# A change to a kernel

A Trainium2 kernel in raw Bass. Each change is traced through the code before it is run; then its result is given, and at the end why.

## The inputs

From the reference program:

~~~python
D_MODEL = 1024
BATCH = 1
SEQ = 256
DEPTH = 2
HEAD_DIM = 64
HEADS_PER_GROUP = 4
GROUP_WIDTH = HEADS_PER_GROUP * HEAD_DIM
N_MIXERS = 4
D_MIX = N_MIXERS * GROUP_WIDTH
MLA_Q_RANK = 192
MLA_KV_RANK = 128
MLA_NOPE_DIM = HEAD_DIM
MLA_ROPE_DIM = 32
MLA_V_DIM = HEAD_DIM
ROPE_THETA = 10000.0
Q_BLOCK = 128
MOBA_BLOCK = 256
MOBA_TOPK = 3
MOBA_Q_CHUNK = 32
CONV_WIDTH = 31
NUM_BUCKETS = 32
MAX_DISTANCE = 1024
NORM_EPS = 1e-6
COLS_MLA = MLA_Q_RANK + MLA_KV_RANK + MLA_ROPE_DIM
COLS_SB = 3 * GROUP_WIDTH
COLS_MOBA = 3 * GROUP_WIDTH
COLS_CONV = 2 * GROUP_WIDTH
COLS_GATE = D_MIX
D_IN_PROJ = COLS_MLA + COLS_SB + COLS_MOBA + COLS_CONV + COLS_GATE
SPLITS = [COLS_MLA, COLS_MLA + COLS_SB, COLS_MLA + COLS_SB + COLS_MOBA,
          COLS_MLA + COLS_SB + COLS_MOBA + COLS_CONV]
CHUNK = 64
N_MIXERS_2 = 2
GLA_HEADS = 4
GLA_DK = D_MODEL // 2
GLA_DV = D_MODEL
GLA_DK_HEAD = GLA_DK // GLA_HEADS
GLA_DV_HEAD = GLA_DV // GLA_HEADS
GLA_GATE_RANK = 16
MAX_REL = 128
def setup_inputs(seed=0):
    out = dict(first_inputs(seed))
    for name, value in second_inputs(seed + 1).items():
        if name != "x":
            out[name + "_2"] = value
    return out
def setup_inputs(seed=0):
    import zlib
    import numpy as np
    out = dict(_drawn_inputs(seed))
    spreads = {}
    factors = {'mla_q_norm_g': 5.222,
     'mla_kv_norm_g': 2.984,
     'conv_ln_b': 3.386,
     'gla_b_gk_2': 7.111,
     'gla_g_norm_2': 23.59,
     'att_b_in_2': 7.52,
     'att_rel_bias_2': 5.903}
    for name, (base, spread) in spreads.items():
        noise = np.random.default_rng([zlib.crc32(name.encode()), seed]).standard_normal(out[name].shape)
        drawn = base * np.exp(spread * noise) if base else spread * noise
        out[name] = __import__('jax').numpy.asarray(drawn.astype(out[name].dtype))
    for name, factor in factors.items():
        out[name] = (out[name] * factor).astype(out[name].dtype)
    return out
~~~

## The kernel

This version passes the check below. Parts that the changes do not touch are left out, as marked.

~~~python
from contextlib import ExitStack
import math
import concourse.bass as bass
from concourse import mybir
import numpy as np
F32 = mybir.dt.float32
U32 = mybir.dt.uint32
I32 = mybir.dt.int32
ALU = mybir.AluOpType
ACT = mybir.ActivationFunctionType
P = 128
S = 256
NT = S // P
D = 1024
KC = D // P
DEPTH = 2
# ... lines 17 to 21 left out
MLA_IN = QR + KVR + RD
# ... lines 23 to 25 left out
GW = H * HD
# ... lines 27 to 29 left out
UNIT = 2048
SLOTS = 6
# ... lines 32 to 50 left out
GLA = 512
# ... lines 52 to 60 left out
NG = 16 + AG
N_GLA = DEPTH * U1
# ... lines 63 to 65 left out
SEVEN = GROUPS - 1
GW_AT = [w + w // 2 for w in range(12)] + [NG - 4 + w for w in range(4)]
GA_AT = [3 * a + 2 for a in range(6)] + [18 + a for a in range(AG - 6)]
ADA_1 = [N_GLA + n for n in GA_AT] + [N_FF0 + 3 + 3 * g for g in range(SEVEN - 1)] + [N_FF0 + 2 + 3 * (SEVEN - 1)]
# ... lines 70 to 74 left out
        self.sem, self.per = sem, per
    def at(self, layer, k):
        return layer * self.per + k if self.per else k
class Chain:
    def __init__(self, eng, sem):
        self.eng, self.sem, self.n = eng, sem, 0
    def do(self, ins):
        ins.then_inc(self.sem, 1)
        self.n += 1
    def pass_waits(self):
        self.eng.sem_inc(self.sem, 1)
        self.n += 1
    def sync(self, back=0):
        self.eng.wait_ge(self.sem, self.n - back)
def build(nc, x, units, cols, small, post_g, consts, onehot, rel_bias, ccol, crow_in, colb_in, ada_rows,
          ln_rows, low_in, gk_in, att_line, v_row, out):
    with ExitStack() as ctx:
        def sb(name, shape, dt=F32):
            return ctx.enter_context(nc.sbuf_tensor(name, shape, dt))
        def sem(name):
            return ctx.enter_context(nc.semaphore(name))
# ... lines 96 to 99 left out
        G, A = bank[:4], bank[4:]
# ... lines 101 to 108 left out
        raw = sb("raw", [P, SLOTS, UNIT])
        xt = sb("xt", [P, NT, D])
        xs = sb("xs", [P, NT, D])
        hT = sb("hT", [P, KC, S])
        gateT = sb("gateT", [P, KC, S])
# ... lines 114 to 154 left out
        arena = sb("arena", [P, ARENA])
# ... lines 156 to 198 left out
        ytmp = view2(NT, D)
# ... lines 200 to 202 left out
        state = view3(3, H, S)
        la, las = (state[:, i].rearrange("p h s -> p (h s)").rearrange("p (t d) -> p t d", t=NT) for i in range(2))
        cum = state[:, 2]
        epos, eneg, eend = view3(H, S), view3(H, S), view3(H, S)
        qf, qb, kf, kb, ke = (view3(H, S) for _ in range(5))
        ken = view3(NT, H, P)
        vg = yT.rearrange("p k s -> p (k s)").rearrange("p (t d) -> p t d", t=NT)
# ... lines 210 to 219 left out
        tsum = view4(4, 4, P)
# ... lines 221 to 226 left out
        used = [sem(f"used{i}") for i in range(SLOTS)]
# ... lines 228 to 232 left out
        act_step, dve_step = sem("act_step"), sem("dve_step")
        ones_ready, rr_psum, rr_ready, cact_ready = sem("ones_ready"), sem("rr_psum"), sem("rr_ready"), sem("cact_ready")
        crow_landed, crow_tanh = sem("crow_landed"), sem("crow_tanh")
        x_new = event("x_new", 2)
# ... lines 237 to 280 left out
        y_part, eps_ready = sem("y_part"), sem("eps_ready")
        var_ready, root_ready = event("var_ready", NT), event("root_ready", NT)
        us_act, us_dve = event("us_act", 3 * KC // 2), event("us_dve", KC // 2)
# ... lines 284 to 290 stand in the diff
            "og_psum", "og_sq", "og_ready", "ogp_ready", "yg_ready"))
        relu_ready, hid_ready = event("relu_ready", 3), event("hid_ready", GROUPS + 1)
        hsum_ready, wsum_ready, seven_ready = event("hsum_ready", SEVEN), event("wsum_ready", SEVEN), event("seven_ready", 1)
        up_half, prod_ready = event("up_half", SEVEN - 1), event("prod_ready", 2 * (SEVEN - 1))
        tsum_ready, usum_ready = event("tsum_ready", 1), event("usum_ready", SEVEN - 1)
# ... lines 296 to 298 left out
        wsum_last = gateT[:].rearrange("p a b -> p (a b)").rearrange("p (i n) -> p i n", i=4)
        usum = [b[:].rearrange("p a b -> p (a b)").rearrange("p (i k n) -> p i k n", i=4, k=4) for b in (ytmp, gateT)]
        SB = G + A[1:4]
        OUT_PARTS = ((0, slice(0, D)), (1, slice(0, 512)), (1, slice(512, D)))
# ... lines 303 to 308 stand in the diff
            eng.wait_ge(used[n % SLOTS], turns + n // SLOTS + 1)
        def wait_output(eng, l, t):
            if t == 0:
# ... lines 312 to 317 left out
        def _(sp):
# ... lines 319 to 322 left out
            for s in range(SLOTS):
                sp.dma_start(raw[:, s, :], units[s, :, :]).then_inc(landed[s], 16)
# ... lines 325 to 328 left out
            with sp.Fori(1, N_UNITS // SLOTS) as i:
                for s in range(SLOTS):
                    sp.wait_ge(used[s], i)
                    sp.dma_start(raw[:, s, :], units[i * SLOTS + s, :, :]).then_inc(landed[s], 16)
            for i, (t, c) in enumerate(OUT_PARTS):
                sp.wait_ge(xu_ready.sem, xu_ready.at(3, i + 1))
                sp.dma_start(out[0, t * P:(t + 1) * P, c], xt[:, t, c]).then_inc(y_out, 16)
# ... lines 336 to 341 stand in the diff
            pool.memset(relb[:], 1.0).then_inc(ones_ready, 1)
            for l in range(DEPTH):
                pool.dma_start(pre[:, l, :], cols[l, :, C_PRE:C_PRE + KC]).then_inc(pre_in, 16)
            def layer_vectors(l):
                if l > 0:
                    pool.wait_ge(x_new.sem, x_new.at(l, 2))
                pool.dma_start(col[:], cols[l, :, :]).then_inc(layer_in.sem, 16)
                pool.dma_start(sm[:], small[l, :, :]).then_inc(layer_in.sem, 16)
                pool.dma_start(gb[:], post_g[l, :, :].to_broadcast([P, D])).then_inc(layer_in.sem, 16)
# ... lines 351 to 354 left out
            pool.dma_start(crow[:], crow_in.to_broadcast([P, D])).then_inc(crow_landed, 16)
# ... lines 356 to 364 left out
            for l in range(1, DEPTH):
                layer_vectors(l)
            pool.wait_ge(x_new.sem, 2 * DEPTH + 2)
            pool.dma_start(gate_row[:].rearrange("p r d -> p (r d)"), ada_rows[:, 0:3 * D].to_broadcast([P, 3 * D])).then_inc(row_in, 16)
# ... lines 369 to 374 stand in the diff
            norm_rows(1)
            pool.wait_ge(xn_ready.sem, xn_ready.at(0, 2))
            pool.dma_start(gate_row[:, 0, :], ada_rows[:, 3 * D:].to_broadcast([P, D])).then_inc(row_in, 16)
            pool.dma_start(vrow[:], v_row.to_broadcast([P, D])).then_inc(line2_in, 16)
# ... lines 379 to 401 left out
        def _(act):
# ... lines 403 to 410 left out
            def head_copy(h0, j, banks, again=False):
# ... lines 412 to 415 left out
                act.activation(probsT[:, b, :], banks[b][:, 0:384], ACT.Copy).then_inc(pt_ready.sem, 1)
            act.wait_ge(ccol_in, 16)
            act.activation(cact[:], cact[:], ACT.Silu).then_inc(cact_ready, 1)
            act.preload_act_table_set("sqrt_and_others")
            act.wait_ge(eps_ready, 2)
            def x_square(l, t):
                act.wait_ge(x_new.sem, x_new.at(l, t + 1))
# ... lines 423 to 442 left out
            act.wait_ge(pre_in, 16 * DEPTH)
            layer_input(0, 0)
            for l in range(DEPTH):
# ... lines 446 to 449 left out
                for t in range(NT):
                    act.activation(mu[:, t, :], A[t][:, 0:MLA_IN], ACT.Copy).then_inc(mu_ready.sem, 1)
# ... lines 452 to 465 left out
                act.activation(qkB[:, 0], G[2][:], ACT.Copy, scale=HD_SCALE).then_inc(qk_ready.sem, 1)
                act.wait_ge(cnp_ready.sem, cnp_ready.at(l, 1))
                act.activation(cT[:, 0, :], A[2][:, 0:S], ACT.Copy, scale=col[:, C_QG:C_QG + 1]).then_inc(ct_ready.sem, 1)
                act.activation(cT[:, 2, :], A[2][:, S:2 * S], ACT.Copy, scale=col[:, C_KVG:C_KVG + 1]).then_inc(ct_ready.sem, 1)
# ... lines 470 to 472 left out
                act.activation(qkB[:, 1], G[3][:], ACT.Copy).then_inc(qk_ready.sem, 1)
                act.wait_ge(up_ready.sem, up_ready.at(l, 1))
                for t in range(NT):
                    act.activation(qn[:, t].rearrange("p h d -> p (h d)"), A[t][:, 0:H * QD], ACT.Copy).then_inc(upc_ready.sem, 1)
                act.wait_ge(up_ready.sem, up_ready.at(l, 2))
                for t in range(NT):
                    kv = A[2 + t][:].rearrange("p (h d) -> p h d", h=H)
                    act.activation(kn[:, t, :, 0:HD], kv[:, :, 0:HD], ACT.Copy).then_inc(upc_ready.sem, 1)
                    act.activation(va[:, t], kv[:, :, HD:], ACT.Copy).then_inc(upc_ready.sem, 1)
                wait_used(act, T1 * l, U_V1)
                for t in range(NT):
                    act.activation(vBC[:, t, :], G[t][:], ACT.Copy).then_inc(v_ready.sem, 1)
# ... lines 485 to 493 left out
                act.activation(qkC[:, 0], G[0][:], ACT.Copy, scale=HD_SCALE).then_inc(qk_ready.sem, 1)
                wait_used(act, T1 * l, U_CK)
                act.activation(qkC[:, 1], G[1][:], ACT.Copy).then_inc(qk_ready.sem, 1)
                for i, (dst, h0, b) in enumerate(((qT, 0, A[2]), (qT, 2, A[3]), (kT, 0, A[1]), (kT, 2, A[2]))):
                    act.wait_ge(qkp_ready.sem, qkp_ready.at(l, i + 1))
                    act.activation(dst[0:QD, h0:h0 + 2, :], b[0:QD, :], ACT.Copy).then_inc(qkT_ready.sem, 1)
# ... lines 500 to 547 left out
            def relu_groups(n0, per):
# ... lines 549 to 551 left out
                for g in range(1, SEVEN):
# ... lines 553 to 555 left out
                    act.activation(prod[:, 0:4].rearrange("p i n -> p (i n)"), A[0][:], ACT.Copy).then_inc(prod_ready.sem, 1)
                    wait_used(act, 0, n0 + 1 + step * (g - 1))
                    act.activation(prod[:, 4:7].rearrange("p i n -> p (i n)"), A[0][:, 0:3 * P], ACT.Copy).then_inc(prod_ready.sem, 1)
# ... lines 559 to 569 left out
            act.activation(low[0:16, :], A[1][0:16, 0:S], ACT.Copy).then_inc(low_ready, 1)
# ... lines 571 to 577 left out
            act.wait_ge(cump_ready, 1)
            for g in range(2):
                act.activation(cum[:, 2 * g:2 * g + 2, :], A[g][:], ACT.Copy).then_inc(cum_ready, 1)
            act.wait_ge(cum_ready, 2)
            act.activation(epos[:], cum[:], ACT.Exp).then_inc(decay_ready, 1)
            act.activation(eneg[:], cum[:], ACT.Exp, scale=-1.0).then_inc(decay_ready, 1)
            for h in range(H):
                for c in range(S // CHUNK):
# ... lines 586 to 603 stand in the diff
            for t in range(NT):
                act.wait_ge(og_psum, t + 1)
                for h in range(H):
                    act.activation(ytmp[:, t, h * S:(h + 1) * S], A[2 * t + h // 2][:, (h % 2) * S:(h % 2 + 1) * S],
                                   ACT.Square, accum_out=ss[:, 4 * t + h:4 * t + h + 1]).then_inc(og_sq, 1)
            gates(2)
# ... lines 610 to 642 left out
        def _(dve):
# ... lines 644 to 658 left out
            def row_unit(n, before, i, dst):
                wait_landed(dve, 0, n)
                for c in range(2):
# ... lines 662 to 672 left out
                    else:
                        ins.then_inc(used[n % SLOTS], 1)
            def column_unit(n, dst):
                wait_landed(dve, 0, n)
                ch.pass_waits()
                for c in range(2):
# ... lines 679 to 683 left out
                    else:
                        ins.then_inc(used[n % SLOTS], 1)
# ... lines 686 to 741 left out
            def coefficients(lay):
                wait_used(dve, 0, (U1 + A_AT[A1 - 1], ADA_1[19])[lay])
# ... lines 744 to 761 left out
                dve.sem_inc(coef_ready.sem, 1)
# ... lines 763 to 771 left out
            def x_scale(l, t):
                dve.wait_ge(ss_ready.sem, ss_ready.at(l, t + 1))
                root_of(t, ssx)
                dve.tensor_scalar(xs[:, t, :], xt[:, t, :], rst[:, t:t + 1], None, ALU.mult).then_inc(xs_ready.sem, 1)
            def y_norm(l, t):
# ... lines 777 to 781 left out
                dve.scalar_tensor_tensor(xt[:, t, :], xs[:, t, :], rst[:, t:t + 1], xt[:, t, :], ALU.mult,
                                         ALU.add).then_inc(x_new.sem, 1)
            dve.memset(xg[:, :, 0:TAPS - 1], 0.0).then_inc(x_new.sem, 2)
# ... lines 785 to 787 left out
            dve.wait_ge(pre_in, 16 * DEPTH)
            for l in range(DEPTH):
# ... lines 790 to 812 left out
                for i, op in enumerate((ALU.subtract, ALU.add)):
                    dve.tensor_tensor(kn[:, :, :, HD + 16 * i:HD + 16 * (i + 1)],
                                      tmp[2 * i].unsqueeze(2).to_broadcast([P, NT, H, 16]),
                                      tmp[2 * i + 1].unsqueeze(2).to_broadcast([P, NT, H, 16]), op).then_inc(rope_ready.sem, 1)
# ... lines 817 to 846 left out
                for i in range(3):
# ... lines 848 to 850 left out
                    dve.tensor_tensor(v, v, keep.unsqueeze(1).to_broadcast([P, nh, P]), ALU.mult).then_inc(nl_ready.sem, 1)
# ... lines 852 to 859 left out
                def gate(g):
# ... lines 861 to 863 left out
                    if g < 3:
                        dve.scalar_tensor_tensor(gateT[:, c, :], th[:], 1.0, x, ALU.add, ALU.mult).then_inc(silu_ready.sem, 1)
                    else:
                        ch.do(dve.tensor_scalar(th[:], th[:], 0.5, 0.5, ALU.mult, ALU.add))
                        ch.sync()
                        dve.tensor_tensor(gateT[:, c, :], th[:], x, ALU.mult).then_inc(silu_ready.sem, 1)
# ... lines 870 to 881 left out
                for v in (v0, v1):
                    dve.tensor_tensor(v, v, keep.unsqueeze(1).to_broadcast([P, H, P]), ALU.mult).then_inc(at_ready.sem, 1)
                head_norm(8 * l, 1)
                for j in range(2 * H):
# ... lines 886 to 909 left out
                    if j == 3:
                        inv_root(2 * l + 2, 2)
                        for t in range(NT):
                            dve.tensor_scalar(cnat[:, t, :], G[2][:, t * GW:(t + 1) * GW], bag[:, t, 0:1],
                                              rs[:, t:t + 1], ALU.subtract, ALU.mult).then_inc(cnat_ready.sem, 1)
# ... lines 915 to 940 left out
            def ada_unit_1(n, idx):
                part, i = idx // 4, idx % 4
                if part in (2, 5):
                    row_unit(n, ADA_1[idx - 1], i, ada[:, part // 3 * D:(part // 3 + 1) * D])
                else:
                    m = (0, 1, 3, 4).index(part)
                    column_unit(n, acc[:, 1, m * KC + 2 * i:m * KC + 2 * i + 2])
# ... lines 948 to 1019 left out
            def x_piece(s, i):
# ... lines 1021 to 1024 left out
                if i < 2:
                    ch.do(dve.tensor_tensor(xt[:, t, :], xs[:, t, :], ln_row[:, 0, :], ALU.mult))
# ... lines 1027 to 1033 left out
                        ins.then_inc(xu_ready.sem, 1)
            def x_rows(s):
                for i in range(4):
                    x_piece(s, i)
# ... lines 1038 to 1044 stand in the diff
                ch.do(dve.tensor_tensor(tsum[:, 0], b[0][1], b[0][0], ALU.subtract))
                ch.do(dve.tensor_tensor(tsum[:, 2], b[1][1], b[0][1], ALU.subtract))
# ... lines 1047 to 1053 stand in the diff
                u = usum[g % 2]
                wait_landed(dve, 0, n)
                ch.do(dve.tensor_tensor(u[:, 0], a[1][0], a[1][1], ALU.add))
                ch.do(dve.tensor_tensor(u[:, 2], a[0][0], a[1][0], ALU.subtract))
                ch.sync(1)
                ch.do(dve.tensor_tensor(u[:, 1], u[:, 0], a[0][0], ALU.subtract))
                ch.sync()
                dve.tensor_tensor(u[:, 3], a[0][1], u[:, 1], ALU.subtract).then_inc(usum_ready.sem, 1)
            def up_half_sums(s, g):
                dve.wait_ge(prod_ready.sem, prod_ready.at(s // 2, 2 * g - 1))
                ch.do(dve.tensor_tensor(csum[:, 0:5:4], prod[:, 0:1].to_broadcast([P, 2, P]), prod[:, 1:3], ALU.add))
# ... lines 1065 to 1067 left out
            def up_rest_sums(s, g):
                dve.wait_ge(prod_ready.sem, prod_ready.at(s // 2, 2 * g))
                ch.do(dve.tensor_tensor(csum[:, 6], csum[:, 4], prod[:, 5], ALU.add))
                ch.do(dve.tensor_tensor(csum[:, 2:4], csum[:, 5:6].to_broadcast([P, 2, P]), prod[:, 4:6], ALU.add))
# ... lines 1072 to 1077 left out
            def hidden_sums(s, g, k):
# ... lines 1079 to 1085 left out
                dve.tensor_tensor(hsum[:, k, 3], a[0][1], hsum[:, k, 1], ALU.subtract).then_inc(hsum_ready.sem, 1)
            def weight_sums(n, w=wsum):
# ... lines 1088 to 1094 left out
                dve.tensor_tensor(w[:, 3], w[:, 1], b[1][0], ALU.subtract).then_inc(wsum_ready.sem, 1)
            def seven_sums(last):
# ... lines 1097 to 1104 left out
                dve.sem_inc(bank_free.sem, 1)
# ... lines 1106 to 1109 left out
                ch.do(dve.tensor_tensor(c[1][0], c[1][0], p[3], ALU.subtract))
                ch.sync(2)
                dve.tensor_tensor(c[0][1], c[0][1], p[2], ALU.add).then_inc(seven_ready.sem, 1)
            def half_residual(s, h):
                lay, g = s // 2, s % 2
                c = slice(h * 512, (h + 1) * 512)
                dve.wait_ge(seven_ready.sem, seven_ready.at(lay, 1))
                for t in range(NT):
                    ch.do(dve.tensor_tensor(ytmp[:, t, c], ytmp[:, t, c], gate_row[:, GATE_ROW[lay, g], c], ALU.mult))
                for t in range(NT):
                    ch.sync(1)
                    ch.do(dve.scalar_tensor_tensor(xt[:, t, c], xt[:, t, c], ALPHA, ytmp[:, t, c], ALU.mult, ALU.add))
# ... lines 1122 to 1128 stand in the diff
                    up_half_sums(s, g + 1)
                    weight_sums(n0 + 2 + step * g)
                    up_rest_sums(s, g + 1)
                    hidden_sums(s, g + 1, (g + 1) % 3)
# ... lines 1133 to 1139 left out
                    if per == 9:
                        ada_unit_1(ADA_1[AG + g], AG + g)
                if per == 9:
                    ada_unit_1(ADA_1[AG + SEVEN - 1], AG + SEVEN - 1)
                    coefficients(1)
                dve.wait_ge(gate_used.sem, gate_used.at(lay, 2))
                dve.wait_ge(xu_ready.sem, xu_ready.at(s - 1, 1))
                seven_sums(n)
                k = SEVEN % 3
                for c in range(2):
# ... lines 1150 to 1175 stand in the diff
                for i, m in enumerate((lower, upper)):
                    if i:
                        dve.wait_ge(att_ready, 2 * t + 1)
                    dve.copy_predicated(att[:, :, t, :], m.unsqueeze(1).to_broadcast([P, H, P]),
                                        A[2 * t + i][:].rearrange("p (h q) -> p h q", h=H)).then_inc(att_ready, 1)
            for c, (b0, b1) in ((1, G[2:4]), (2, G[0:2])):
# ... lines 1182 to 1186 left out
                for h in range(H):
                    e = (c + 1) * CHUNK - 1
                    dve.scalar_tensor_tensor(state[:, c, h, :], state[:, c - 1, h, :], epos[:, h, e:e + 1],
                                             (b0, b1)[h // 2][:, (h % 2) * S:(h % 2 + 1) * S], ALU.mult,
                                             ALU.add).then_inc(st_ready, 1)
            for a in (4, 5):
                ada_unit_1(ADA_1[a], a)
# ... lines 1194 to 1200 left out
            for q in range(4):
                dve.wait_ge(ogp_ready, q + 1)
                for i in range(2):
                    c = 2 * q + i
                    dve.scalar_tensor_tensor(yT[:, c, :], G[q][:, i * S:(i + 1) * S], colb[:, B_GN + c:B_GN + c + 1],
                                             gateT[:, c, :], ALU.mult, ALU.mult).then_inc(yg_ready, 1)
# ... lines 1207 to 1257 left out
        def _(pe):
            def unit_t(turns, n, act_t, b):
                s = n % SLOTS
                wait_landed(pe, turns, n)
                for c in range(2):
                    for k in range(KC):
                        mm = pe.matmul(b[:, c * S:(c + 1) * S], raw[:, s, k * 256 + c * P:k * 256 + (c + 1) * P],
                                       act_t[:, k, :], start=(k == 0), stop=(k == KC - 1))
                mm.then_inc(used[s], 1)
            def unit_n(turns, n, act_t, banks, half, width=512):
                s = n % SLOTS
                wait_landed(pe, turns, n)
                for t in range(NT):
                    for k in range(4):
                        mm = pe.matmul(banks[t][:, 0:width], act_t[:, 4 * half + k, t * P:(t + 1) * P],
                                       raw[:, s, k * 512:k * 512 + width],
                                       start=(half == 0 and k == 0), stop=(half == 1 and k == 3))
                mm.then_inc(used[s], 1)
# ... lines 1276 to 1305 left out
            def first_units(l, t):
                for half, u in enumerate((U_MLA0, U_MLA1)):
                    wait_landed(pe, T1 * l, u)
                    for k in range(4):
                        if t == 1 and half == 1:
                            pe.wait_ge(ht_dve.sem, ht_dve.at(l, k + 1))
                        else:
                            pe.wait_ge(ht_act.sem, ht_act.at(l, 8 * t + 4 * half + k + 1))
# ... lines 1314 to 1316 left out
                    if t == NT - 1:
                        mm.then_inc(used[u % SLOTS], 1)
            def last_units(l):
                for u in (U_O2, U_O3):
                    wait_landed(pe, T1 * l, u)
                for t in range(NT):
                    for i, u in enumerate((U_O2, U_O3)):
# ... lines 1324 to 1326 left out
                        if t == 1:
                            mm.then_inc(used[u % SLOTS], 1)
# ... lines 1329 to 1471 left out
            def modulation(lay):
                wait_used(pe, 0, (U1 + A_AT[3], ADA_1[23])[lay])
# ... lines 1474 to 1491 left out
            def unit_tile(s, n, b, t, after=0):
# ... lines 1493 to 1501 left out
                if t == NT - 1:
                    mm.then_inc(used[n % SLOTS], 1)
            def seven_products(s, n, g, part=None, stop=False, wsum=wsum):
# ... lines 1505 to 1507 left out
                def product(i, x, y):
                    return pe.matmul(SB[i][:], x, y, start=False, stop=stop)
# ... lines 1510 to 1514 left out
                if part != 0:
# ... lines 1516 to 1521 left out
                    product(3, a[1][1], wsum[:, 3]).then_inc(used[n % SLOTS], 1)
            def up_products(s, n, g, part):
# ... lines 1524 to 1526 left out
                def product(i, x, y):
                    for k in range(4):
                        mm = pe.matmul(A[0][:, i * P:(i + 1) * P], x(k), y(k), start=k == 0, stop=k == 3)
                    return mm
# ... lines 1531 to 1536 left out
                elif part == "half":
                    pe.wait_ge(tsum_ready.sem, tsum_ready.at(lay, 1))
                    pe.wait_ge(usum_ready.sem, usum_ready.at(lay, g))
                    product(2, lambda k: u[:, 1, k], lambda k: tsum[:, 1, k])
                    product(3, lambda k: u[:, 2, k], lambda k: tsum[:, 2, k]).then_inc(up_half.sem, 1)
                else:
# ... lines 1543 to 1545 left out
                    product(2, lambda k: u[:, 3, k], lambda k: hT[:, 4 + k, P:S]).then_inc(used[n % SLOTS], 1)
            def last_group(s, n):
# ... lines 1548 to 1550 left out
                for c in range(2):
# ... lines 1552 to 1556 left out
                    mm.then_inc((last_up.sem, used[n % SLOTS])[c], 1)
# ... lines 1558 to 1568 left out
                mm.then_inc(used[n % SLOTS], 1)
            def net(s, n0, per):
# ... lines 1571 to 1576 left out
                for b in SB:
                    if b is A[3]:
                        up_products(s, n0 + 1, 1, "half")
                        pe.wait_ge(relu_ready.sem, relu_ready.at(s // 2, 1))
                    pe.matmul(b[:], zeros[:, 0:P], zeros[:], start=True, stop=False)
                for g in range(SEVEN - 1):
                    n = n0 + 1 + step * g
                    if g > 0:
                        up_products(s, n, g + 1, "first tile")
                        up_products(s, n, g + 1, "half")
                    seven_products(s, n + 1, g, 0)
                    up_products(s, n, g + 1, "rest")
                    seven_products(s, n + 1, g, 1)
# ... lines 1590 to 1595 stand in the diff
                for w in range(2):
                    unit_tile(0, N_GLA + GW_AT[w], G[w], t, 3 + 4 * w if t == 0 else 0)
                if t == 0:
                    modulation(0)
            pe.wait_ge(gla_in, 32)
            for k in range(KC):
                wait_tile(0, 1, k)
                mm = pe.matmul(A[1][0:16, 0:S], wlow[:, k, :], hT[:, k, :], start=(k == 0), stop=(k == KC - 1))
            mm.then_inc(lowp_ready, 1)
            pe.wait_ge(low_ready, 1)
            pe.wait_ge(gate_used.sem, 2)
# ... lines 1607 to 1644 stand in the diff
                    mm = pe.matmul(b[h // 2][:, (h % 2) * S:(h % 2 + 1) * S], ken[r, c // 2, h, :],
                                   vg[r, c // 2, h * S:(h + 1) * S], start=True, stop=True)
                mm.then_inc(stp_ready, 1)
            pe.wait_ge(st0_ready, 2)
            for t in range(NT):
# ... lines 1650 to 1652 left out
                for h in range(H):
                    o = A[2 * t + h // 2][:, (h % 2) * S:(h % 2 + 1) * S]
                    if t > 0:
                        pe.matmul(o, att[:, h, t, :], vg[:, t, h * S:(h + 1) * S], start=True, stop=False)
                    for c in range(2 * t, 2 * t + 2):
                        r = slice(CHUNK * (c % 2), CHUNK * (c % 2) + CHUNK)
                        if t == 0:
                            mm = pe.matmul(o[r, :], att[:, h, t, r], vg[:, t, h * S:(h + 1) * S], start=True, stop=c == 0)
                        if c > 0:
                            mm = pe.matmul(o[r, :], qf[:, h, c * CHUNK:(c + 1) * CHUNK], state[:, c - 1, h, :],
                                           start=False, stop=True)
                mm.then_inc(og_psum, 1)
            for g in range(2, 4):
                unit_t(0, N_GLA + GW_AT[8 + g], hT, G[g])
            pe.wait_ge(og_ready, 8)
            for q in range(4):
                if q == 2:
                    pe.wait_ge(gate_ready, 4)
# ... lines 1671 to 1681 left out
            for t in range(NT):
                for h in range(2):
# ... lines 1684 to 1688 left out
                    else:
                        mm.then_inc(used[(n + h) % SLOTS], 1)
# ... lines 1691 to 1693 left out
            def value_tile(qd, t):
# ... lines 1695 to 1699 left out
                if t == NT - 1:
                    mm.then_inc(used[n % SLOTS], 1)
# ... lines 1702 to 1722 left out
            def four_heads(qd, more=True):
# ... lines 1724 to 1748 left out
                else:
# ... lines 1750 to 1758 left out
                    out_part(N_ATT + 13, G[3], 1, 0, 4, start=True).then_inc(used[(N_ATT + 13) % SLOTS], 1)
                    out_part(N_ATT + 14, G[1], 1, 6, 8, stop=True).then_inc(used[(N_ATT + 14) % SLOTS], 1)
                    out_part(N_ATT + 15, G[3], 1, 4, 8, stop=True).then_inc(used[(N_ATT + 15) % SLOTS], 1)
# ... lines 1762 to 1805 left out
def t_unit(w, c0):
    return w[:, c0:c0 + 256].reshape(KC, P, 256).transpose(1, 0, 2).reshape(P, UNIT)
def n_unit(w, c0, half, width=512):
    u = np.zeros((P, 4, 512), w.dtype)
    u[:, :, :width] = w[half * 512:(half + 1) * 512, c0:c0 + width].reshape(4, P, width).transpose(1, 0, 2)
    return u.reshape(P, UNIT)
# ... lines 1812 to 1820 left out
def lay_out(i):
# ... lines 1822 to 1825 left out
    g0 = cv0 + 2 * GW
    cols, small = [], []
    for l in range(DEPTH):
        w, wo = i["w_in"][l], i["w_out"][l]
        v = np.concatenate([w[:, sb0 + 2 * GW:mo0], w[:, mo0 + 2 * GW:cv0]], 1)
        ws = [n_unit(w, 0, 0, MLA_IN), n_unit(w, 0, 1, MLA_IN), t_unit(w, cv0), t_unit(w, cv0 + GW)]
        ws += [t_unit(w, sb0), t_unit(w, sb0 + GW), n_unit(v, 0, 0), n_unit(v, 0, 1)]
        ws += [t_unit(w, mo0), t_unit(w, mo0 + GW)]
        ws += [t_unit(w, g0 + 256 * g) for g in range(4)]
        ws += [n_unit(wo, 512 * c, half) for half in range(2) for c in range(2)]
        layer = [None] * U1
        for n, u in zip(W_AT, ws):
            layer[n] = u
        for a, n in enumerate(A_AT):
# ... lines 1840 to 1842 left out
        cols.append(np.concatenate([
# ... lines 1844 to 1849 left out
        small.append(np.concatenate([
            uq.reshape(2, P, H * QD).transpose(1, 0, 2).reshape(P, 768), i["mla_w_ukv"][l],
            i["conv_pw_w"][l].reshape(2, P, GW).transpose(1, 0, 2).reshape(P, 512)], 1))
    ada1 = [ada_unit(i["w_ada_2"][1], a) if a // 4 in (2, 5) else ada_columns(i["w_ada_2"][1], a // 4, a % 4)
# ... lines 1854 to 1861 stand in the diff
        part[n] = u
    units += part
    for l in range(DEPTH):
        w1, w2 = i["ff_w1_2"][l], i["ff_w2_2"][l]
        f1 = [t_unit(w1, 256 * g) for g in range(GROUPS)]
        f2 = [w2[256 * g:256 * (g + 1)].reshape(2, P, D).transpose(1, 0, 2).reshape(P, UNIT) for g in range(GROUPS)]
        units.append(f1[0])
        for g in range(1, SEVEN):
            units += [f1[g], f2[g - 1]]
            if l == 0:
                units.append(ada1[AG + g - 1])
        units.append(f2[SEVEN - 1])
        if l == 0:
            units.append(ada1[AG + SEVEN - 1])
        units += [f1[SEVEN], f2[SEVEN]]
        if l == 0:
            w, wo = i["att_w_in_2"][0], i["att_w_out_2"][0]
            for qd in range(H):
                units += [t_unit(w, part * D + GW * qd) for part in range(3)]
            units += [n_unit(wo, 512 * c, half) for half in range(2) for c in range(2)]
    b_ada, b_in = i["b_ada_2"].reshape(DEPTH, 6, D), i["att_b_in_2"][0].reshape(3, D)
    ln_g, ln_b = i["ln_g_2"].reshape(2 * DEPTH, D), i["ln_b_2"].reshape(2 * DEPTH, D)
# ... lines 1884 to 1899 left out
def kernel(**inputs):
# ... lines 1901 to 1904 left out
    args = [nc.dram_tensor(n, a.shape, F32, kind="ExternalInput").ap() for n, a in arrays.items()]
    args.append(nc.dram_tensor("out_dram", (1, S, D), F32, kind="ExternalOutput").ap())
    build(nc, *args)
    return run(nc, [arrays], core_ids=[0]).results[0]["out_dram"]
~~~

## The check

Each version is built for the chip and then run in the instruction-level simulator with its race detector on. The run must end, and the outputs must be finite and agree with the reference within bounds. A version can fail by a data race, a semaphore race, a deadlock, NaN or inf, wrong values, a read of memory that it has not written, or a refusal by the build. The simulator fills memory that was never written with NaN and refuses most reads of bytes that still belong to an earlier tile.

## Change 1, to the kernel above

~~~diff
--- before.py
+++ after.py
@@ -284,7 +284,7 @@
         xn_ready, xu_ready = event("xn_ready", 2), event("xu_ready", 1)
         lowp_ready, low_ready, lgp_ready, las_ready = (sem(n) for n in ("lowp_ready", "low_ready", "lgp_ready", "las_ready"))
         la_ready, cump_ready, cum_ready, decay_ready = (sem(n) for n in ("la_ready", "cump_ready", "cum_ready", "decay_ready"))
-        qkm_ready, vg_ready, gate_ready = sem("qkm_ready"), sem("vg_ready"), sem("gate_ready")
+        qkm_ready, gate_ready = sem("qkm_ready"), sem("gate_ready")
         attp_ready, att_ready, kep_ready, ken_ready = (sem(n) for n in ("attp_ready", "att_ready", "kep_ready", "ken_ready"))
         stp_ready, st0_ready, st_ready = sem("stp_ready"), sem("st0_ready"), sem("st_ready")
         og_psum, og_sq, og_ready, ogp_ready, yg_ready = (sem(n) for n in (
@@ -303,6 +303,20 @@
         bc_ready, cur_ready = event("bc_ready", 1), event("cur_ready", 2)
         qa_ready, ka_ready = event("qa_ready", 2), event("ka_ready", 2)
         v4_ready, oq_ready = event("v4_ready", 2), event("oq_ready", 1)
+        four = lambda b: b.rearrange("p (i k n) -> p i k n", i=4, k=4)
+        flat = lambda b: b[:].rearrange("p a b -> p (a b)")
+        mix_tsum = four(flat(xs))
+        MIX_SUMS = [four(flat((ytmp, gateT)[u % 2])) for u in range(7)]
+        MIX_SUMS.append(four(state[:, 0:2].rearrange("p i h s -> p (i h s)")))
+        MIX_BANKS = ((G[2], G[3]), (A[2], A[3]), (G[2], G[3]), (A[2], A[3]), (A[0], A[1]), (A[2], A[3]),
+                     (G[0], G[1]), (G[2], G[3]))
+        MIX_OUT = [[ke[:, 2 * u + c].rearrange("p (t n) -> p t n", t=NT) for c in range(2)] for u in range(2)]
+        MIX_OUT += [[vg[:, :, S * u + c * P:S * u + (c + 1) * P] for c in range(2)] for u in range(4)]
+        MIX_OUT += [[gateT[:, 2 * u + c].rearrange("p (t n) -> p t n", t=NT) for c in range(2)] for u in range(2)]
+        mix_tmp = [b[:, 0:384].rearrange("p (i n) -> p i n", i=3) for b in (
+            ken.rearrange("p t h d -> p (t h d)"), cum.rearrange("p h s -> p (h s)"))]
+        msum_ready, mtsum_ready, mix_drained, pool_step = (sem(n) for n in (
+            "msum_ready", "mtsum_ready", "mix_drained", "pool_step"))
         def wait_landed(eng, turns, n):
             eng.wait_ge(landed[n % SLOTS], 16 * (turns + n // SLOTS + 1))
         def wait_used(eng, turns, n):
@@ -336,6 +350,7 @@
             sp.wait_ge(y_out, 16 * len(OUT_PARTS))
         @block.gpsimd
         def _(pool):
+            ch = Chain(pool, pool_step)
             pool.memset(zeros[:], 0.0).then_inc(zeros_ready, 1)
             pool.memset(eps[:], LN_EPS).then_inc(eps_ready, 1)
             pool.memset(eps_x[:], EPS).then_inc(eps_ready, 1)
@@ -369,6 +384,25 @@
             pool.dma_start(ln_row[:].rearrange("p g d -> p (g d)"), ln_rows[0, :, :].to_broadcast([P, 2 * D])).then_inc(lnrow_in, 16)
             pool.memset(low[0:32, :], 1.0).then_inc(low_ones, 1)
             pool.memset(att[:], 0.0).then_inc(att_zero, 1)
+            def mixer_weights(u):
+                n = N_GLA + GW_AT[2 + u]
+                w = raw[:, n % SLOTS, :].rearrange("p (k n) -> p k n", k=KC)
+                a = [[w[:, 4 * k:4 * k + 4, c * P:(c + 1) * P] for k in range(2)] for c in range(2)]
+                d = MIX_SUMS[u]
+                wait_landed(pool, 0, n)
+                if u >= 2:
+                    wait_used(pool, 0, N_GLA + GW_AT[u])
+                ch.do(pool.tensor_tensor(d[:, 0], a[1][0], a[1][1], ALU.add))
+                ch.do(pool.tensor_tensor(d[:, 2], a[0][0], a[1][0], ALU.subtract))
+                ch.sync(1)
+                ch.do(pool.tensor_tensor(d[:, 1], d[:, 0], a[0][0], ALU.subtract))
+                ch.sync()
+                pool.tensor_tensor(d[:, 3], a[0][1], d[:, 1], ALU.subtract).then_inc(msum_ready, 1)
+            pool.wait_ge(x_new.sem, x_new.at(DEPTH, 2))
+            for u in range(8):
+                if u == 7:
+                    pool.wait_ge(cump_ready, 1)
+                mixer_weights(u)
             def norm_rows(s):
                 pool.wait_ge(xu_ready.sem, xu_ready.at(s - 1, 1))
                 pool.dma_start(ln_row[:].rearrange("p g d -> p (g d)"), ln_rows[s, :, :].to_broadcast([P, 2 * D])).then_inc(lnrow_in, 16)
@@ -586,18 +620,19 @@
                     e = (c + 1) * CHUNK
                     act.activation(eend[:, h, e - CHUNK:e], cum[:, h, e - CHUNK:e], ACT.Exp, scale=-1.0,
                                    bias=cum[:, h, e - 1:e]).then_inc(decay_ready, 1)
-            for c in range(2):
-                wait_used(act, 0, N_GLA + GW_AT[5 + 2 * c])
-                for t in range(NT):
-                    act.activation(vg[:, t, c * 512:(c + 1) * 512], A[(2 + t, t)[c]][:], ACT.Copy).then_inc(vg_ready, 1)
-            def gates(g0):
-                for g in (g0, g0 + 1):
-                    wait_used(act, 0, N_GLA + GW_AT[8 + g])
-                    act.activation(gateT[:, 2 * g:2 * g + 2, :], G[g][:], ACT.Silu).then_inc(gate_ready, 1)
-            gates(0)
             act.wait_ge(kep_ready, 1)
             for t in range(NT):
                 act.activation(ken[:, t].rearrange("p h d -> p (h d)"), G[2 + t][:], ACT.Copy).then_inc(ken_ready, 1)
+            def gates(g0):
+                for g in (g0, g0 + 1):
+                    c = slice(2 * g, 2 * g + 2)
+                    if g0 == 0:
+                        act.wait_ge(mix_drained, 7 + g)
+                        act.activation(gateT[:, c, :], gateT[:, c, :], ACT.Silu).then_inc(gate_ready, 1)
+                    else:
+                        wait_used(act, 0, N_GLA + GW_AT[8 + g])
+                        act.activation(gateT[:, c, :], G[g][:], ACT.Silu).then_inc(gate_ready, 1)
+            gates(0)
             act.wait_ge(stp_ready, 1)
             for g in range(2):
                 act.activation(state[:, 0, 2 * g:2 * g + 2, :], G[g][:], ACT.Copy).then_inc(st0_ready, 1)
@@ -1038,7 +1073,7 @@
             def square(s):
                 dve.wait_ge(relu_ready.sem, relu_ready.at(s // 2, 1))
                 dve.tensor_tensor(hid[:, 0], relu[:], relu[:], ALU.mult).then_inc(hid_ready.sem, 1)
-            def token_sums(s):
+            def token_sums(s, tsum, told):
                 dve.wait_ge(us_act.sem, us_act.at(s, 12))
                 dve.wait_ge(us_dve.sem, us_dve.at(s, 4))
                 b = [[hT[:, 4 * k:4 * k + 4, t * P:(t + 1) * P] for t in range(NT)] for k in range(2)]
@@ -1047,7 +1082,7 @@
                 ch.sync(1)
                 ch.do(dve.tensor_tensor(tsum[:, 1], b[1][1], tsum[:, 0], ALU.subtract))
                 ch.sync()
-                dve.tensor_tensor(tsum[:, 3], b[1][0], tsum[:, 1], ALU.subtract).then_inc(tsum_ready.sem, 1)
+                dve.tensor_tensor(tsum[:, 3], b[1][0], tsum[:, 1], ALU.subtract).then_inc(told, 1)
             def up_sums(n, g):
                 w = raw[:, n % SLOTS, :].rearrange("p (k n) -> p k n", k=KC)
                 a = [[w[:, 4 * k:4 * k + 4, c * P:(c + 1) * P] for k in range(2)] for c in range(2)]
@@ -1122,7 +1157,7 @@
                 ch.sync()
             def groups(s, n0, per):
                 step, lay = per // 3, s // 2
-                token_sums(s)
+                token_sums(s, tsum, tsum_ready.sem)
                 square(s)
                 hidden_sums(s, 0, 0)
                 for g in range(SEVEN - 1):
@@ -1150,26 +1185,54 @@
                     dve.wait_ge(relu_ready.sem, relu_ready.at(lay, 2 + c))
                     dve.tensor_tensor(hid[:, k, c], relu[:, c], relu[:, c], ALU.mult).then_inc(hid_ready.sem, 1)
                     half_residual(s, c)
+            def mixer_sums(u):
+                b = [x[:].rearrange("p (i n) -> p i n", i=4) for x in MIX_BANKS[u]]
+                c, o = mix_tmp[u // 3 > 0], MIX_OUT[u]
+                wait_used(dve, 0, N_GLA + GW_AT[2 + u])
+                ch.do(dve.tensor_copy(c[:, 2], b[0][:, 0]))
+                ch.sync()
+                ch.do(dve.tensor_tensor(o[0][:, 0], c[:, 2], b[0][:, 1], ALU.add))
+                ch.do(dve.tensor_tensor(c[:, 0], c[:, 2], b[0][:, 2], ALU.add))
+                ch.sync()
+                ch.do(dve.tensor_tensor(c[:, 1], c[:, 0], b[0][:, 3], ALU.add))
+                ch.do(dve.tensor_tensor(c[:, 2], c[:, 0], b[1][:, 1], ALU.add))
+                ch.sync(1)
+                ch.do(dve.tensor_tensor(o[1], c[:, 1:2].to_broadcast([P, NT, P]), b[1][:, 0:2], ALU.add))
+                ch.sync(1)
+                ch.do(dve.tensor_tensor(o[0][:, 1], c[:, 2], b[1][:, 2], ALU.add))
+                ch.sync()
+                dve.sem_inc(mix_drained, 1)
             stage_tiles(0, UB[1][1])
+            token_sums(0, mix_tsum, mtsum_ready)
             gate_rows(0)
             ada_unit_1(ADA_1[0], 0)
             dve.wait_ge(las_ready, 1)
             for t in range(NT):
                 dve.scalar_tensor_tensor(la[:, t, :], A[t][:], 0.0, las[:, t, :], ALU.min, ALU.subtract).then_inc(la_ready, 1)
             ada_unit_1(ADA_1[1], 1)
-            for i, u in enumerate((1, 3)):
-                wait_used(dve, 0, N_GLA + GW_AT[u])
+            mixer_sums(0)
+            mixer_sums(1)
+            for i in range(2):
                 dve.wait_ge(decay_ready, 18 if i else 2)
                 for g in range(2):
-                    b, c = G[2 * i + g][:].rearrange("p (h s) -> p h s", h=2), slice(2 * g, 2 * g + 2)
+                    b, c = G[g][:].rearrange("p (h s) -> p h s", h=2), slice(2 * g, 2 * g + 2)
                     if i == 0:
                         for dst, e in ((qf, epos), (qb, eneg)):
                             dve.scalar_tensor_tensor(dst[:, c, :], b, GLA_SCALE, e[:, c, :], ALU.mult, ALU.mult).then_inc(qkm_ready, 1)
                     else:
-                        for dst, e in ((kf, eneg), (kb, epos), (ke, eend)):
-                            dve.tensor_tensor(dst[:, c, :], b, e[:, c, :], ALU.mult).then_inc(qkm_ready, 1)
-            for a in (2, 3):
-                ada_unit_1(ADA_1[a], a)
+                        for dst, e in ((kf, eneg), (kb, epos)):
+                            dve.tensor_tensor(dst[:, c, :], ke[:, c, :], e[:, c, :], ALU.mult).then_inc(qkm_ready, 1)
+                        dve.wait_ge(qkm_ready, 6 + 3 * g)
+                        dve.tensor_tensor(ke[:, c, :], ke[:, c, :], eend[:, c, :], ALU.mult).then_inc(qkm_ready, 1)
+                if i == 0:
+                    mixer_sums(2)
+            mixer_sums(3)
+            ada_unit_1(ADA_1[2], 2)
+            mixer_sums(4)
+            mixer_sums(5)
+            ada_unit_1(ADA_1[3], 3)
+            mixer_sums(6)
+            mixer_sums(7)
             dve.wait_ge(att_zero, 1)
             for t in range(NT):
                 dve.wait_ge(attp_ready, t + 1)
@@ -1590,6 +1653,27 @@
                 n = n0 + 1 + step * (SEVEN - 1)
                 seven_products(s, n, SEVEN - 1, stop=True, wsum=wsum_last)
                 last_group(s, n + step - 1)
+            def mixer_unit(u, free=None):
+                n = N_GLA + GW_AT[2 + u]
+                w = raw[:, n % SLOTS, :].rearrange("p (k n) -> p k n", k=KC)
+                a, b, ts = MIX_SUMS[u], MIX_BANKS[u], mix_tsum
+                def product(i, x, y):
+                    for k in range(4):
+                        l, r = (y(k), x(k)) if 2 <= u < 6 else (x(k), y(k))
+                        mm = pe.matmul(b[i // 4][:, (i % 4) * P:(i % 4 + 1) * P], l, r, start=k == 0, stop=k == 3)
+                    return mm
+                wait_landed(pe, 0, n)
+                if free is not None:
+                    pe.wait_ge(mix_drained, free)
+                product(0, lambda k: w[:, k, 0:P], lambda k: hT[:, k, 0:P])
+                product(1, lambda k: w[:, 4 + k, 0:P], lambda k: hT[:, 4 + k, 0:P])
+                pe.wait_ge(mtsum_ready, 1)
+                pe.wait_ge(msum_ready, u + 1)
+                product(2, lambda k: a[:, 1, k], lambda k: ts[:, 1, k])
+                product(3, lambda k: a[:, 2, k], lambda k: ts[:, 2, k])
+                product(4, lambda k: w[:, 4 + k, P:S], lambda k: ts[:, 3, k])
+                product(5, lambda k: a[:, 0, k], lambda k: ts[:, 0, k])
+                product(6, lambda k: a[:, 3, k], lambda k: hT[:, 4 + k, P:S]).then_inc(used[n % SLOTS], 1)
             for t in range(NT):
                 pe.wait_ge(x_new.sem, x_new.at(DEPTH, t + 1))
                 transposes(0, t, xt, UB[t])
@@ -1607,38 +1691,39 @@
             for t in range(NT):
                 mm = pe.matmul(A[t][:], low[0:17, t * P:(t + 1) * P], wgk[0:17, :], start=True, stop=True)
             mm.then_inc(lgp_ready, 1)
-            for w in range(2, 4):
-                unit_t(0, N_GLA + GW_AT[w], hT, G[w])
+            mixer_unit(0)
+            mixer_unit(1)
             pe.wait_ge(la_ready, 2)
             for h in range(H):
                 for t in range(NT):
                     mm = pe.matmul(A[h // 2][:, (h % 2) * S + t * P:(h % 2) * S + (t + 1) * P], la[:, t, h * P:(h + 1) * P],
                                    cummat, start=True, stop=True)
             mm.then_inc(cump_ready, 1)
-            for half in range(2):
-                unit_n(0, N_GLA + GW_AT[4 + half], hT, A[2:4], half)
+            mixer_unit(2, 1)
+            mixer_unit(3, 2)
             pe.wait_ge(cum_ready, 2)
-            for half in range(2):
-                unit_n(0, N_GLA + GW_AT[6 + half], hT, A[0:2], half)
-            for g in range(2):
-                pe.wait_ge(qkm_ready, 2 * g + 2)
-                unit_t(0, N_GLA + GW_AT[8 + g], hT, G[g])
+            mixer_unit(4)
+            mixer_unit(5, 4)
+            pe.wait_ge(qkm_ready, 4)
+            mixer_unit(6)
             pe.wait_ge(qkm_ready, 10)
             for t in range(NT):
                 for h in range(H):
                     mm = pe.transpose(G[2 + t][:, h * P:(h + 1) * P], ke[:, h, t * P:(t + 1) * P], ident)
             mm.then_inc(kep_ready, 1)
-            pe.wait_ge(vg_ready, 4)
+            pe.wait_ge(ken_ready, 2)
+            mixer_unit(7)
+            pe.wait_ge(mix_drained, 6)
             for t in range(NT):
                 c = slice(t * P, (t + 1) * P)
                 for i, (k, q) in enumerate(((kf, qf), (kb, qb))):
                     for h in range(H):
                         mm = pe.matmul(A[2 * t + i][:, h * P:(h + 1) * P], k[:, h, c], q[:, h, c], start=True, stop=True)
                 mm.then_inc(attp_ready, 1)
-            pe.wait_ge(gate_ready, 2)
-            pe.wait_ge(ken_ready, 2)
             for c, b in ((0, G[0:2]), (1, G[2:4]), (2, G[0:2])):
-                if c == 2:
+                if c < 2:
+                    pe.wait_ge(mix_drained, 7 + c)
+                else:
                     pe.wait_ge(st0_ready, 2)
                 r = slice(CHUNK * (c % 2), CHUNK * (c % 2) + CHUNK)
                 for h in range(H):
@@ -1854,8 +1939,7 @@
             for a in range(6 * D // 256)]
     w, wo = i["gla_w_in_2"][0], i["gla_w_out_2"][0]
     ws = [t_unit(w, 256 * c) for c in range(4)]
-    ws += [n_unit(w, 2 * GLA + 512 * c, half) for c in range(2) for half in range(2)]
-    ws += [t_unit(w, 2 * GLA + D + 256 * c) for c in range(4)]
+    ws += [t_unit(w, 2 * GLA + 256 * c) for c in range(8)]
     ws += [n_unit(wo, 512 * c, half) for half in range(2) for c in range(2)]
     part = [None] * NG
     for n, u in zip(GW_AT + GA_AT, ws + ada1[:AG]):
~~~

### Trace

1. Hunks in order.
 - The semaphore `vg_ready` goes.
 - New views appear: `mix_tsum` over `xs`, `MIX_SUMS` over `ytmp`/`gateT`/`state[:, 0:2]`, and `mix_tmp` over `ken` and `cum`. `MIX_BANKS` and `MIX_OUT` are new, with `MIX_OUT` in `ke`, `vg` and `gateT`. Four semaphores are added.
 - Pool gets a Chain and `mixer_weights(0..7)` before `norm_rows(1)`.
 - ACT loses the `vg` copies, and `gates(0)` moves behind the `ken` copies and runs in place.
 - DVE: `token_sums` takes its destination and semaphore, and `mixer_sums` is added around the q/k scaling.
 - PE: `mixer_unit` replaces `unit_t`/`unit_n` for eight units, with new waits.
 - Host: the v columns become `t_unit` layout.

2. Unit indices. `GW_AT[2+u]` for u = 0..7 is 3, 4, 6, 7, 9, 10, 12, 13. The new `ws` holds 4 + 8 + 4 = 16 units, as before. `GLA` is 512, so `ws[2:4]` are k, `ws[4:8]` are v and `ws[8:12]` are gate. Thus u = 0,1 is k, 2..5 is v, and 6,7 is the first half of the gate, which matches `MIX_OUT`.

3. Is the algebra right? With a[c][k] = A and b[k][t] = B:
 - Pool forms d0 = A21+A22, d2 = A11-A21, d1 = d0-A11, d3 = A12-d1.
 - The token sums are T0 = B12-B11, T2 = B22-B12, T1 = B22-T0, T3 = B21-T1.
 - The products are p0 = A11B11, p1 = A12B21, p2 = d1T1, p3 = d2T2, p4 = A22T3, p5 = d0T0, p6 = d3B22.
 - DVE forms C11 = p0+p1, U2 = p0+p2, U3 = U2+p3, U4 = U2+p5, C21 = U3+p4, C22 = U3+p5 and C12 = U4+p6.
 - This is the seven-product form with T3 negated, so p4 is added. It is correct.

4. For u = 2..5 the operands are swapped, so each product comes out as [token, column]. `o[c][:, t]` is then `vg[:, t, S*u+c*P : ...]`, with u running over 0..3 inside that comprehension. The layout is right.

5. PSUM. Each product is a closed start/stop group of 128 columns. `start=True` clears bits over the whole bank, but not data, as the Trainium skill's PSUM page says, and no group is open across it. Column block 3 of the second bank is never read. Every DVE instruction has at most one PSUM input. Pool touches SBUF only.

6. DVE chain inside `mixer_sums`. `c[:, 2]` is overwritten by U4: has C11 finished reading it? The full `ch.sync()` after U2 covers both. `ch.sync(1)` after U4 covers U3, the next one covers U4, and a full sync precedes `sem_inc(mix_drained, 1)`.

7. Bank reuse.
 - u0: G2, G3, as the old third and fourth units.
 - u1: A2, A3, earlier than before. PE has by then waited for `wait_tile(0, 1, k)` for every k, and for `gate_used` 2. The bodies of `modulation` and `stage_tiles` are left out.
 - u2: waits drained 1. u3: drained 2.
 - u4: A0, A1 after `cum_ready` 2. u5: drained 4.
 - u6: G0, G1 after `qkm_ready` 4, the four q reads.
 - Transposes into G2, G3: `qkm_ready` 10 lies behind `mixer_sums(2)`.
 - u7: `ken_ready` 2. Attention in A0..A3: drained 6. States: drained 7, then 8.
 All close.

8. Removed DVE wait on `GW_AT[1]` before q is read from G0, G1. `mixer_sums(0)` waits for `used` of unit 3, issued later on PE. Matmuls complete in program order according to the TensorE page, so q is complete.

9. In-place ke. `qkm_ready` is 4 after q. For g = 0, kf and kb make 6 and the wait is 6; ke makes 7. For g = 1 it reaches 9, the wait is 9, and ke makes 10. The overwrite follows the reads, and PE's 10 is still exact. `ke` itself comes from sums 0 and 1, both fully synced.

10. Scratch. `mix_tmp[0]` (ken) serves u = 0..2. ACT writes ken only after `kep_ready`, behind `qkm_ready` 10. `mix_tmp[1]` (cum) serves u = 3..7. DVE has waited `decay_ready` 18 = 2 + 16 exponentials, so ACT's reads are over. The scan writes `state[:, 2]` later on DVE.

11. Pool sums. From u = 2, `wait_used(GW_AT[u])` names exactly mixer unit u-2, the previous owner of the same buffer. For u = 7, `state[:, 0:2]` held la and las. `cump_ready` means PE read la, and PE had waited `la_ready` 2, so las was read too. ACT's later write of `state[:, 0]` waits `stp_ready`, behind u7 on PE. Pool's raw reads end before `used`, since product 6 is behind `msum_ready` u+1. The slot cannot be reloaded early. All accesses stay in their own partitions, so no Q7 core reads another's output.

12. `xs`, `ytmp` and `gateT` come from the layers. Pool waits `x_new` at 6, after the last y norm. DVE writes `xs` after `stage_tiles(0, ...)`. `gateT[:, 0:4]` gets u6 and u7 after unit 5's sums in `gateT` were read by PE, which issued u6 after u5. `ytmp` is next written by ACT squares behind `og_psum`, after u6.

13. Removed PE wait `gate_ready` 2. What then orders the Silu of `gateT[:, 0:4]` before DVE's `yT` products for q = 0, 1? ACT issues `gates(0)` before the `st0_ready` copies and before the squares behind `og_psum`. PE waits `st0_ready` 2, then `og_ready` 8, before it signals `ogp_ready`. ScalarE's queue is strict FIFO, and the `st0_ready` copies come after both Silus. This leans on in-order completion of ACT rather than on a named count. DVE lines 1194 to 1200 are left out. q = 2 onward has `gate_ready` 4.

14. Deadlock.
 - DVE: token sums, ada0, la, ada1, sums 0, 1, q scaling, sums 2, k scaling, sums 3, ada2, sums 4, 5, ada3, sums 6, 7.
 - PE: u0, u1, cump, u2, u3, u4, u5, u6, transposes, u7.
 - Sums 0 need only u0. `decay_ready` needs cump, which needs la, issued before sums 0. u5 needs sums 3, which needs u3. u7 needs ken, which needs `qkm_ready` 10, before sums 3.
 - ACT now does ken before `gates(0)`. With the old order, Silu of g = 1 would wait for u7 while u7 waits for ken; the move removes that cycle.
 - Ring: loading unit 9 needs unit 3 used, 11 needs ada1 (5), 12 needs 6, 13 needs 7. ada2 (8) is needed first by unit 14. No cycle.

15. `vg` (over `yT`) is written by DVE in sums 2..5. Readers on PE stand behind drained 7, which includes 6. The attention times `vg` comes later still, so the deleted `vg_ready` is covered.

16. Weighing. No fault is found. The riskiest spots are the Silu ordering for q = 0, 1, carried by `pe.wait_ge(st0_ready, 2)` behind ACT's FIFO, and the early use of A2/A3 and `ken`/`ke`, partly resting on left-out lines. Rounding grows slightly, as in the feed-forward that already uses this scheme. The change is expected to pass.

Verdict before the run: it passes the check (chance of passing: 80 in 100).

### Result

The version passed the check. It also gave the right result on a Trainium2 chip.

## Why change 1 passed

A near version failed with a data race:

~~~text
RaceCondition: Single-core race (core 0)
WRITE(arena) without proper synchronization with prior op READ(arena) which is DVE instruction #622, but this WRITE is only synchronized with DVE instructions through #604.
Prior Instruction I-2035 : DVE TensorTensor wait:S[dve_step]>=426 out=[dt.float32@yT_set+1792:[[2048, 128], [1, 128]]] in=[dt.float32@arena_set+19040:[[21104, 128], [1, 128]], dt.float32@bank_set+3840:[[4096, 128], [1, 128]]] op=AluOpType.add  update:S[dve_step]++1
[cut]
~~~

From that version to this one:

~~~diff
--- before.py
+++ after.py
@@ -1188,5 +1188,5 @@
             def mixer_sums(u):
                 b = [x[:].rearrange("p (i n) -> p i n", i=4) for x in MIX_BANKS[u]]
-                c, o = mix_tmp[u // 6], MIX_OUT[u]
+                c, o = mix_tmp[u // 3 > 0], MIX_OUT[u]
                 wait_used(dve, 0, N_GLA + GW_AT[2 + u])
                 ch.do(dve.tensor_copy(c[:, 2], b[0][:, 0]))
~~~

The easiest place to break is the scratch of `mixer_sums`. `mix_tmp[0]` lies over `ken`, and ACT fills `ken` once `act.wait_ge(kep_ready, 1)` passes. PE's transposes behind that wait need `qkm_ready` 10, which DVE reaches after `mixer_sums(2)` but before `mixer_sums(3)`. `c, o = mix_tmp[u // 3 > 0], MIX_OUT[u]` therefore keeps only u = 0..2 in `ken` and puts u = 3..7 in `cum`. DVE has by then waited `decay_ready` 18, so ACT's reads of `cum` are done.

The near version's `mix_tmp[u // 6]` left u = 3..5 in `ken`. PE passes `mixer_unit(5, 4)` before the transposes, so ACT is ordered after the sums of u = 3 but not after u = 4 and 5. The message fits. `yT_set+1792` is 1024 + 3·256, the t = 1, c = 0 output of u = 5. `bank_set+3840` is 7·512 + 256, block 2 of A[3]. So #622 is the last add of `mixer_sums(5)`. The writer is not named in what is printed; it is likely ACT's copy into `ken`. #604 is likely the end of the sums of u = 3. The rule, that an overwrite must be ordered after the earlier read, comes from the message; the missing order comes from the code.

The trace in hindsight. The forecast was right. Step 10 decided it: `ken` for u = 0..2, behind `qkm_ready` 10, and `cum` from u = 3 behind 2 + 16 = 18. It did not point out that `mixer_unit(5, 4)` also orders the sums of u = 3 before the transposes.

One clause is too wide. Step 11 says that from u = 2 the wait names "the previous owner of the same buffer"; that is true for u = 2..6, but at u = 7 the buffer is `state[:, 0:2]`, while unit 5 used `gateT`. The same step then covers u = 7 through `cump_ready`.

Steps 7 and 13 rested partly on left-out lines. The simulator pass settles their orders for the checker, and the chip gave the right result. The recounted sums in steps 2, 9 and 14 hold.

To carry over. When scratch for a repeated helper borrows a buffer that another engine fills later, find which call is the last one ordered before that fill, and check that every later call uses other bytes whose readers have already been waited for, or is itself ordered after that fill and its readers.
